# MoE slot-to-token list built on chip by matmul instead of through a DRAM scatter and read-back

A Trainium2 kernel in raw Bass, reviewed for correctness before it was run.

## The reference

~~~python
import jax, jax.numpy as jnp
from jax import lax
import numpy as np
D_MODEL = 1024
BATCH = 1
SEQ = 256
DEPTH = 2
HEAD_DIM = 64
N_Q_HEADS = 8
N_KV_HEADS = 2
GQA_GROUP = N_Q_HEADS // N_KV_HEADS
ATTN_WIDTH = N_Q_HEADS * HEAD_DIM
KV_WIDTH = N_KV_HEADS * HEAD_DIM
WINDOW = 128
BLOCK = 128
CONV_WIDTH = D_MODEL - ATTN_WIDTH
CONV_KERNEL = 31
IN_PROJ_WIDTH = ATTN_WIDTH + 2 * KV_WIDTH + 2 * CONV_WIDTH
D_FF_DENSE = 2816
N_EXPERTS = 8
TOP_K = 2
D_FF_EXPERT = 3584
N_DENSE = (DEPTH + 1) // 2
N_MOE = DEPTH // 2
NORM_EPS = 1e-6
kernel_name = "hybrid_swa_sink_conformer_moe"
def rms_norm(x, g):
    xf = x.astype(jnp.float32)
    y = xf * lax.rsqrt(jnp.mean(xf * xf, axis=-1, keepdims=True) + NORM_EPS)
    return (y * g.astype(jnp.float32)).astype(x.dtype)
def layer_norm(x, g, b):
    xf = x.astype(jnp.float32)
    mu = jnp.mean(xf, axis=-1, keepdims=True)
    var = jnp.mean(jnp.square(xf - mu), axis=-1, keepdims=True)
    y = (xf - mu) * lax.rsqrt(var + NORM_EPS)
    return (y * g.astype(jnp.float32) + b.astype(jnp.float32)).astype(x.dtype)
def alibi_slopes():
    h = jnp.arange(1, N_Q_HEADS + 1, dtype=jnp.float32)
    return jnp.exp2(-8.0 * h / N_Q_HEADS)
def sliding_window_attention(q, k, v, sinks):
    B, S = q.shape[0], q.shape[1]
    nb = S // BLOCK
    qb = q.reshape(B, nb, BLOCK, N_KV_HEADS, GQA_GROUP, HEAD_DIM)
    def band(t):
        t = t.reshape(B, nb, BLOCK, N_KV_HEADS, HEAD_DIM)
        prev = jnp.pad(t, ((0, 0), (1, 0), (0, 0), (0, 0), (0, 0)))[:, :-1]
        return jnp.concatenate([prev, t], axis=2)
    kb, vb = band(k), band(v)
    scores = jnp.einsum('bnqkgd,bnskd->bnkgqs', qb, kb,
                        preferred_element_type=jnp.float32) * (HEAD_DIM ** -0.5)
    dist = (jnp.arange(BLOCK)[:, None] + BLOCK) - jnp.arange(2 * BLOCK)[None, :]
    valid = (dist >= 0) & (dist < WINDOW)
    first_blk_pad = (jnp.arange(nb)[:, None, None] == 0) & (jnp.arange(2 * BLOCK) < BLOCK)[None, None, :]
    valid = valid[None] & ~first_blk_pad
    slopes = alibi_slopes().reshape(N_KV_HEADS, GQA_GROUP)
    scores = scores - slopes[:, :, None, None] * dist.astype(jnp.float32)
    scores = jnp.where(valid[None, :, None, None], scores, -jnp.inf)
    sink = jnp.broadcast_to(sinks.astype(jnp.float32).reshape(N_KV_HEADS, GQA_GROUP, 1, 1),
                            scores.shape[:-1] + (1,))
    probs = jax.nn.softmax(jnp.concatenate([scores, sink], axis=-1), axis=-1)[..., :-1]
    out = jnp.einsum('bnkgqs,bnskd->bnqkgd', probs.astype(v.dtype), vb)
    return out.reshape(B, S, ATTN_WIDTH)
def conformer_conv(u, gate, w_dw, b_dw, ln_g, ln_b):
    h = u * jax.nn.sigmoid(gate)
    hp = jnp.pad(h, ((0, 0), (CONV_KERNEL - 1, 0), (0, 0)))
    h = lax.conv_general_dilated(hp, w_dw[:, None, :].astype(h.dtype), window_strides=(1,),
                                 padding='VALID', dimension_numbers=('NWC', 'WIO', 'NWC'),
                                 feature_group_count=CONV_WIDTH) + b_dw
    h = layer_norm(h, ln_g, ln_b)
    return jax.nn.silu(h)
def dense_swiglu(h, w_gate, w_up, w_down):
    return (jax.nn.silu(h @ w_gate) * (h @ w_up)) @ w_down
def moe_swiglu(h, w_router, w_gate, w_up, w_down):
    B, S, D = h.shape
    t = h.reshape(-1, D)
    logits = (t @ w_router).astype(jnp.float32)
    top_v, top_i = lax.top_k(logits, TOP_K)
    top_w = jax.nn.softmax(top_v, axis=-1)
    combine = jnp.sum(jax.nn.one_hot(top_i, N_EXPERTS, dtype=jnp.float32) * top_w[..., None], axis=1)
    out = jnp.zeros_like(t)
    for e in range(N_EXPERTS):
        y = (jax.nn.silu(t @ w_gate[e]) * (t @ w_up[e])) @ w_down[e]
        out = out + combine[:, e:e + 1].astype(t.dtype) * y
    return out.reshape(B, S, D)
def setup_inputs(seed: int = 0) -> dict:
    key = jax.random.key(seed)
    ks = jax.random.split(key, 24)
    f32 = jnp.float32
    nrm = lambda k, shape, scale: jax.random.normal(k, shape, f32) * scale
    return {
        "x": nrm(ks[0], (BATCH, SEQ, D_MODEL), 1.0),
        "attn_norm_g": 1.0 + nrm(ks[1], (DEPTH, D_MODEL), 0.02),
        "w_in": nrm(ks[2], (DEPTH, D_MODEL, IN_PROJ_WIDTH), D_MODEL ** -0.5),
        "q_norm_g": 1.0 + nrm(ks[3], (DEPTH, HEAD_DIM), 0.02),
        "k_norm_g": 1.0 + nrm(ks[4], (DEPTH, HEAD_DIM), 0.02),
        "sinks": nrm(ks[5], (DEPTH, N_Q_HEADS), 0.5),
        "conv_w": nrm(ks[6], (DEPTH, CONV_KERNEL, CONV_WIDTH), CONV_KERNEL ** -0.5),
        "conv_b": nrm(ks[7], (DEPTH, CONV_WIDTH), 0.02),
        "conv_ln_g": 1.0 + nrm(ks[8], (DEPTH, CONV_WIDTH), 0.02),
        "conv_ln_b": nrm(ks[9], (DEPTH, CONV_WIDTH), 0.02),
        "w_out": nrm(ks[10], (DEPTH, D_MODEL, D_MODEL), D_MODEL ** -0.5),
        "ffn_norm_g": 1.0 + nrm(ks[11], (DEPTH, D_MODEL), 0.02),
        "dense_w_gate": nrm(ks[12], (N_DENSE, D_MODEL, D_FF_DENSE), D_MODEL ** -0.5),
        "dense_w_up": nrm(ks[13], (N_DENSE, D_MODEL, D_FF_DENSE), D_MODEL ** -0.5),
        "dense_w_down": nrm(ks[14], (N_DENSE, D_FF_DENSE, D_MODEL), D_FF_DENSE ** -0.5),
        "w_router": nrm(ks[15], (N_MOE, D_MODEL, N_EXPERTS), D_MODEL ** -0.5),
        "moe_w_gate": nrm(ks[16], (N_MOE, N_EXPERTS, D_MODEL, D_FF_EXPERT), D_MODEL ** -0.5),
        "moe_w_up": nrm(ks[17], (N_MOE, N_EXPERTS, D_MODEL, D_FF_EXPERT), D_MODEL ** -0.5),
        "moe_w_down": nrm(ks[18], (N_MOE, N_EXPERTS, D_FF_EXPERT, D_MODEL), D_FF_EXPERT ** -0.5),
    }
def reference(x, attn_norm_g, w_in, q_norm_g, k_norm_g, sinks, conv_w, conv_b, conv_ln_g,
              conv_ln_b, w_out, ffn_norm_g, dense_w_gate, dense_w_up, dense_w_down,
              w_router, moe_w_gate, moe_w_up, moe_w_down):
    B, S, _ = x.shape
    o_k = ATTN_WIDTH
    o_v = o_k + KV_WIDTH
    o_c = o_v + KV_WIDTH
    o_g = o_c + CONV_WIDTH
    for layer in range(DEPTH):
        h = rms_norm(x, attn_norm_g[layer])
        proj = h @ w_in[layer]
        q = proj[..., :o_k].reshape(B, S, N_Q_HEADS, HEAD_DIM)
        k = proj[..., o_k:o_v].reshape(B, S, N_KV_HEADS, HEAD_DIM)
        v = proj[..., o_v:o_c].reshape(B, S, N_KV_HEADS, HEAD_DIM)
        q = rms_norm(q, q_norm_g[layer])
        k = rms_norm(k, k_norm_g[layer])
        attn_out = sliding_window_attention(q, k, v, sinks[layer])
        conv_out = conformer_conv(proj[..., o_c:o_g], proj[..., o_g:], conv_w[layer],
                                  conv_b[layer], conv_ln_g[layer], conv_ln_b[layer])
        x = x + jnp.concatenate([attn_out, conv_out], axis=-1) @ w_out[layer]
        h = rms_norm(x, ffn_norm_g[layer])
        if layer % 2 == 0:
            i = layer // 2
            x = x + dense_swiglu(h, dense_w_gate[i], dense_w_up[i], dense_w_down[i])
        else:
            i = layer // 2
            x = x + moe_swiglu(h, w_router[i], moe_w_gate[i], moe_w_up[i], moe_w_down[i])
    return x
_drawn_inputs = setup_inputs
def setup_inputs(seed=0):
    import zlib
    import numpy as np
    out = dict(_drawn_inputs(seed))
    spreads = {}
    factors = {'q_norm_g': 3.058, 'k_norm_g': 5.324, 'sinks': 2.879}
    for name, (base, spread) in spreads.items():
        noise = np.random.default_rng([zlib.crc32(name.encode()), seed]).standard_normal(out[name].shape)
        drawn = base * np.exp(spread * noise) if base else spread * noise
        out[name] = __import__('jax').numpy.asarray(drawn.astype(out[name].dtype))
    for name, factor in factors.items():
        out[name] = (out[name] * factor).astype(out[name].dtype)
    return out
~~~

## The kernel before

This version passed the check below.

Parts that the change does not touch are left out, as marked.

~~~python
from contextlib import ExitStack
import concourse.bass as bass
from concourse import mybir
F32 = mybir.dt.float32
F32R = mybir.dt.float32r
I32 = mybir.dt.int32
BF16 = mybir.dt.bfloat16
ALU = mybir.AluOpType
ACT = mybir.ActivationFunctionType
AX = mybir.AxisListType
P = 128
WINDOW = 128
RAW_RING = 6
PART_RING = 3
SLOT = 2048
TERMS = ((0, 0), (0, 1), (1, 0))
def hybrid_trunk(nc, x, attn_norm_g, w_in, q_norm_g, k_norm_g, sinks, conv_w, conv_b, conv_ln_g,
                 conv_ln_b, w_out, ffn_norm_g, dense_w_gate, dense_w_up, dense_w_down,
                 w_router, moe_w_gate, moe_w_up, moe_w_down, out):
    _, S, D = x.shape
    L, _, IN_W = w_in.shape
    HD = q_norm_g.shape[1]
    NH = sinks.shape[1]
    TAPS, CW = conv_w.shape[1], conv_w.shape[2]
    AW = NH * HD
    KVW = (IN_W - AW - 2 * CW) // 2
    NKV = KVW // HD
    DFF = dense_w_gate.shape[2]
    NE, EFF = moe_w_gate.shape[1], moe_w_gate.shape[3]
    NB = S // P
    KC = D // P
    CC = CW // P
    HP = NH // 2
    PAD = TAPS - 1
    QUAD = 32
    TG = (TAPS + 3) // 4
    CG = CW // QUAD
    REP = S + 4 * (TG - 1)
    PITCH = PAD + S + 2
    SPAN = PITCH + REP
    T1_BANK = (0, 1, 6, 7)
    CHANNEL_SLOT = {(0, 0): 0, (0, 1): 1, (1, 0): 2, (1, 1): 6}
    Q_SLOT, KV_SLOT, OUT_SLOT = 3, 5, 7
    PROB_BANK = (0, 6, 2)
    CONV_BANK = 4
    BY_BANK = (0, 2, 1, 3, 4, 6, 5, 7)
    EPS = 1e-6
    assert NB == 2 and KC == 8 and CC == 4 and HD == 64 and NKV == 2 and NH == 8 and L == 2
    FRONT_SLOTS = 11
    DG = DFF // 256
    EG = EFF // 512
    S_FRONT = [0, FRONT_SLOTS + 3 * DG]
    S_DENSE = FRONT_SLOTS
    S_MOE = S_FRONT[1] + FRONT_SLOTS
    PAIR = 6 * 2 * EG
    S_OVER = S_MOE + NE * EG * 6
    OVER = 6 * EG
    def at(i, per, const):
        return const if i is None else i * per + const
    with ExitStack() as ctx:
        def sb(name, shape, dt=F32):
            return ctx.enter_context(nc.sbuf_tensor(name, shape, dt))
        def sem(name):
            return ctx.enter_context(nc.semaphore(name))
# ... lines 65 to 105 left out
        tok_i = sb("tok_i", [P, NB], I32)
        slot_tok = sb("slot_tok", [P, NE], I32)
        base_e = sb("base_e", [P, NE])
        key_e = sb("key_e", [P, NE])
# ... lines 110 to 113 left out
        moved = sb("moved", [P, NE])
        pos_e = sb("pos_e", [P, NE])
        order_i = sb("order_i", [P, NE], I32)
        room = sb("room", [P, NE])
        is_last = sb("is_last", [P, NE])
        last_pos = sb("last_pos", [P, NB])
        last_s = sb("last_s", [P, 2, NB])
        base_ei = sb("base_ei", [P, NE], I32)
        tri8 = sb("tri8", [P, NE, NE])
        lg = sb("lg", [P, NB, NE])
        cmp_a = sb("cmp_a", [P, NB, NE, NE])
        rank = sb("rank", [P, NB, NE])
        selr = sb("selr", [P, 2, NB, NE])
        sel = sb("sel", [P, NB, NE], BF16)
        possel = sb("possel", [P, NB, NE])
        pos = sb("pos", [P, NB, NE])
        counts = sb("counts", [P, NB + 1, NE])
        exp_e = sb("exp_e", [P, NE])
        list_i = sb("list_i", [P, 2, NB], I32)
        place_a = sb("place_a", [P, NB, NE])
        place_b = sb("place_b", [P, 2, NB, NE])
        place_c = sb("place_c", [P, NE + 1, NE])
        tmp8 = sb("tmp8", [P, 2, NB, NE])
        top_l = sb("top_l", [P, 2, NB])
        top_w = sb("top_w", [P, 2, NB])
        zt = sb("zt", [P, NB])
        den = sb("den", [P, NB])
        row_d = sb("row_d", [P, NE])
        row_f = sb("row_f", [P, 2, NB])
        row_i = sb("row_i", [P, 2, NB], I32)
        late_i = sb("late_i", [P, 2, NB], I32)
        place_d = sb("place_d", [P, NB, NE])
        not_last = sb("not_last", [P, NE])
        last_w = sb("last_w", [P, NB])
        last_t = sb("last_t", [P, 2, NB])
        slot_of = sb("slot_of", [P, NB, P], F32R)
        over_f = sb("over_f", [P, NE])
        over_i = sb("over_i", [P, NE], I32)
        before_i = sb("before_i", [P, NE + 1], I32)
        before_f = sb("before_f", [P, NE + 1])
        ps = ctx.enter_context(nc.psum_tensor("ps", [P, 8, 512], F32))
        MAX_OVER = (2 * S) // (P + 1)
        h_dram = nc.dram_tensor("h_rows", (S, D + 8), F32, kind="Internal").ap()
        slot_dram = nc.dram_tensor("slot_tokens", (S * NE, 1), I32, kind="Internal").ap()
        y_dram = nc.dram_tensor("y_slots", ((NE - 1 + MAX_OVER) * P + 1, D), F32, kind="Internal").ap()
        zero_r = sb("zero_r", [P, P], F32R)
        CONST_LOADS = 16 * (3 + 4)
        GAIN = (0, L * KC, KC, L * KC + KC)
        DVE_CONSTS = 8
        ZERO_ROW = (NE - 1 + MAX_OVER) * P
        GATHER_AT = 4
        SMALL, HALF = NE - 2, P // 2
        FULL = [p for p in range(NE) if p != SMALL]
        ORDER = {p: n for n, p in enumerate(FULL)}
        FULLS = len(FULL)
        SMALL_AT = (4, 10, 17, 23, 30, 36, 43)
        STEPS = []
        for n, step in enumerate((p, g) for p in FULL for g in range(EG)):
            if n in SMALL_AT:
                STEPS.append((SMALL, SMALL_AT.index(n)))
            STEPS.append(step)
        SMALL_ROWS_AT = 2
        LAST_AT = STEPS.index((NE - 1, 0))
        SMALL_LAST = STEPS.index((SMALL, EG - 1))
        assert len(SMALL_AT) == EG and STEPS.index((SMALL, 0)) > SMALL_ROWS_AT + 1 and LAST_AT < SMALL_LAST
        small_rows = cat[0][:, 0:4, :].rearrange("p k t -> p (k t)").rearrange("p (k c) -> p k c", k=KC)
        small_act = cat[0][:, 4:6, :].rearrange("p k t -> p (k t)").rearrange("p (f c) -> p f c", f=4)
        hpad_f = hpad[:, :, :].rearrange("p c s -> p (c s)")
        lower = [hpad_f[0:HALF, m * 512:(m + 1) * 512] for m in range(2)]
        lower_y = cacc[:, :, :].rearrange("p c t -> p (c t)")[0:HALF, :]
        small_y = gnorm[0:HALF, 0, :]
        h_flat = h_td[:, :, :].rearrange("p b d -> p (b d)")
        sig = [t.rearrange("p (c t) -> p c t", c=2) for t in (h_flat[:, D:D + 2 * S], work_b[:, 512:512 + 2 * S])]
        q_n = work_b[:, 1024:1024 + NB * AW].rearrange("p (b n) -> p b n", b=NB)
        q_sq = h_flat[:, D:D + NB * AW].rearrange("p (b n) -> p b n", b=NB)
        ln_sq = h_flat[:, 0:CC * S].rearrange("p (c t) -> p c t", c=CC)
        ln_sd = h_flat[:, D:D + S]
        ln_r = h_flat[:, D + S:D + 2 * S]
        ln_total = [gnorm[:, 0, n * S:(n + 1) * S] for n in range(2)]
        ln_pairs = gnorm[:, 0, 2 * S:4 * S].rearrange("p (c t) -> p c t", c=2)
        k_sq = work_a[:, 0:NB * KVW].rearrange("p (b n) -> p b n", b=NB)
        kdup = work_a[:, 512:1024].rearrange("p (b g r d) -> p b g r d", b=NB, g=NKV, r=2)
# ... lines 196 to 202 left out
        VEC = 3 * L * CC
# ... lines 204 to 263 left out
        SECOND = ((0, 6), (6, 11), (11, 16))
# ... lines 265 to 308 left out
        zdiff_done = sem("zdiff_done")
        onehot_done = sem("onehot_done")
        over_ready = sem("over_ready")
        z_done = sem("z_done")
        counted = sem("counted")
        gathered = sem("gathered")
        tok_ready = sem("tok_ready")
        h_stored = sem("h_stored")
        lgT_ready = sem("lgT_ready")
        summed = sem("summed")
        counts_copied = sem("counts_copied")
        place_step = sem("place_step")
        list_cleared = sem("list_cleared")
        tokens_listed = sem("tokens_listed")
        list_read = sem("list_read")
        rows_read = sem("rows_read")
        rows_scaled = sem("rows_scaled")
        xg_high_done = sem("xg_high_done")
        xg_low_done = sem("xg_low_done")
        y_copied = sem("y_copied")
        y_stored = sem("y_stored")
        y_free = sem("y_free")
        zeros_stored = sem("zeros_stored")
        passes_ended = sem("passes_ended")
        order_ready = sem("order_ready")
        small_high_done = sem("small_high_done")
        small_low_done = sem("small_low_done")
# ... lines 336 to 362 left out
        VAL, GATE = AW + 2 * KVW, AW + 2 * KVW + CW
# ... lines 364 to 384 left out
        ROWS = [(b, r) for b in range(NB) for r in range(2)]
# ... lines 386 to 397 left out
        def _(sp):
# ... lines 399 to 452 left out
            def expert_steps(s, experts, following, i, per):
                groups = [(e, g) for e in experts for g in range(EG)]
                for n, (e, g) in enumerate(groups):
# ... lines 456 to 458 left out
                    down(s + 6 * n + (4 if after is not None else 0), e, g, i, per)
            def bcast(ap):
                return ap.partition_broadcast(P)
            def constants():
# ... lines 463 to 487 left out
            def expert_at(p):
                if p not in experts:
                    sp.wait_ge(order_ready, 1)
                    experts[p] = sp.value_load(order_i[0:1, p:p + 1], min_val=0, max_val=NE - 1)
                return experts[p]
# ... lines 493 to 505 left out
        def _(pool):
# ... lines 507 to 512 left out
            pool.memset(tri8[:, :, :], 1.0).then_inc(pool_consts, 1)
            pool.iota(iota_c[:, :].bitcast(I32), pattern=[[1, P]], base=1, channel_multiplier=0).then_inc(pool_consts, 1)
            pool.iota(base_ei[:, :], pattern=[[P, NE]], base=0, channel_multiplier=0).then_inc(pool_consts, 1)
            pool.iota(ndist[:, :].bitcast(I32), pattern=[[1, 2 * P]], base=-P, channel_multiplier=-1).then_inc(pool_consts, 1)
            pool.wait_ge(pool_consts, 5)
            pool.affine_select(out=tri[:, :], in_=tri[:, :], compare_op=ALU.is_ge, fill=0.0, base=-1,
                               pattern=[[1, P]], channel_multiplier=-1).then_inc(pool_consts, 1)
            pool.affine_select(out=tri8[:, :, :], in_=tri8[:, :, :], compare_op=ALU.is_ge, fill=0.0, base=-1,
                               pattern=[[1, NE], [-1, NE]], channel_multiplier=0).then_inc(pool_consts, 1)
            pool.tensor_copy(iota_c[:, :], iota_c[:, :].bitcast(I32)).then_inc(pool_consts, 1)
            pool.tensor_copy(base_e[:, :], base_ei[:, :]).then_inc(pool_consts, 1)
            pool.tensor_copy(ndist[:, :], ndist[:, :].bitcast(I32)).then_inc(pool_consts, 1)
            pool.wait_ge(pool_consts, 10)
            pool.affine_select(out=ndist[:, :], in_=ndist[:, :], compare_op=ALU.is_ge, fill=-1e30, base=P,
# ... lines 527 to 537 left out
            def conv(l):
# ... lines 539 to 543 left out
                for c in range(CC):
                    if c == 3:
                        pool.wait_ge(qk_ss_done, 2 * l + 1)
                    pool.tensor_tensor(wconv[c], mask[:, :].unsqueeze(1).unsqueeze(1).to_broadcast([P, TG, 4, QUAD]),
                                       taps[:, l, :, c, :].unsqueeze(3).to_broadcast([P, TG, 4, QUAD]), ALU.mult).then_inc(wconv_built, 1)
                pool.wait_ge(glu_done, 2 * l + 2)
                for n in range(*SECOND[1]):
# ... lines 551 to 555 left out
            def link(ins):
                steps[0] += 1
                ins.then_inc(place_step, 1)
                pool.wait_ge(place_step, steps[0])
            def add_up(total, t):
                for n in (4, 2):
                    link(pool.tensor_tensor(t[..., 0:n], t[..., 0:n], t[..., n:2 * n], ALU.add))
                link(pool.tensor_tensor(total, t[..., 0], t[..., 1], ALU.add))
            def list_tokens():
                pool.wait_ge(ranked, 1)
                for r in range(2):
                    link(pool.tensor_tensor(tmp8[:, r], selr[:, r], lg[:, :, :], ALU.mult))
                add_up(top_l[:, :, :], tmp8)
                link(pool.tensor_tensor(zt[:, :], top_l[:, 1], top_l[:, 0], ALU.subtract))
                pool.tensor_tensor(zt[:, :], zt[:, :], rstd[:, 3, :], ALU.mult).then_inc(zdiff_done, 1)
                pool.wait_ge(counts_copied, 1)
                pool.wait_ge(order_ready, 1)
                link(pool.tensor_scalar(place_a[:, :, :], counts[:, 0:NB, :], float(NE), None, ALU.mult))
                link(pool.tensor_tensor(place_a[:, :, :], place_a[:, :, :], pos_e[:, :].unsqueeze(1).to_broadcast([P, NB, NE]), ALU.add))
                for r in range(2):
                    link(pool.tensor_tensor(place_b[:, r], selr[:, r], place_a[:, :, :], ALU.mult))
                add_up(row_f[:, :, :], place_b)
                link(pool.tensor_copy(list_i[:, :, :], row_f[:, :, :]))
                pool.wait_ge(list_cleared, 16)
                for b in range(NB):
                    for r in range(2):
                        pool.indirect_dma_start(out=slot_dram[:, :], out_offset=bass.IndirectOffsetOnAxis(ap=list_i[:, r, b:b + 1], axis=0),
                                                in_=tok_i[:, b:b + 1], in_offset=None).then_inc(tokens_listed, 16)
                pool.wait_ge(tokens_listed, 16 * 2 * NB)
                pool.dma_start(slot_tok[:, :], slot_dram[0:NE * P, :].rearrange("(p e) o -> p (e o)", p=P)).then_inc(list_read, 16)
                pool.wait_ge(list_read, 16)
            def place():
                link(pool.tensor_scalar(room[:, :], is_small[:, :], float(HALF - P), float(P), ALU.mult, ALU.add))
                link(pool.tensor_tensor(over_f[:, :], counts[:, NB, :], room[:, :], ALU.subtract))
                link(pool.tensor_scalar(over_f[:, :], over_f[:, :], 0.0, None, ALU.is_gt))
                link(pool.tensor_copy(over_i[:, :], over_f[:, :]))
                link(pool.tensor_copy(place_c[:, NE, :], over_f[:, :]))
                link(pool.tensor_tensor(place_c[:, 0:NE, :], tri8[:, :, :], over_f[:, :].unsqueeze(1).to_broadcast([P, NE, NE]), ALU.mult))
                add_up(before_f[:, :], place_c)
                pool.tensor_copy(before_i[:, :], before_f[:, :]).then_inc(over_ready, 1)
                link(pool.tensor_scalar(base_e[:, :], pos_e[:, :], float(P), None, ALU.mult))
                link(pool.tensor_scalar(row_d[:, :], before_f[:, 0:NE], float(P), float(P * (NE - 1)), ALU.mult, ALU.add))
                link(pool.tensor_tensor(row_d[:, :], row_d[:, :], room[:, :], ALU.subtract))
                link(pool.tensor_tensor(row_d[:, :], row_d[:, :], base_e[:, :], ALU.subtract))
                room_b = room[:, :].unsqueeze(1).to_broadcast([P, NB, NE])
                base = base_e[:, :].unsqueeze(1).to_broadcast([P, NB, NE])
                link(pool.tensor_tensor(place_a[:, :, :], counts[:, 0:NB, :], base, ALU.add))
                link(pool.tensor_scalar(place_a[:, :, :], place_a[:, :, :], float(-ZERO_ROW), None, ALU.add))
                link(pool.tensor_scalar(not_last[:, :], pos_e[:, :], float(NE - 1), None, ALU.is_lt))
                link(pool.tensor_tensor(place_d[:, :, :], counts[:, 0:NB, :], room_b, ALU.subtract))
                link(pool.tensor_scalar(place_d[:, :, :], place_d[:, :, :], 0.0, None, ALU.is_lt))
                link(pool.tensor_tensor(place_d[:, :, :], place_d[:, :, :], not_last[:, :].unsqueeze(1).to_broadcast([P, NB, NE]), ALU.mult))
                link(pool.tensor_tensor(place_d[:, :, :], place_d[:, :, :], place_a[:, :, :], ALU.mult))
                pick(row_i, place_d)
                link(pool.tensor_tensor(place_a[:, :, :], place_a[:, :, :], row_d[:, :].unsqueeze(1).to_broadcast([P, NB, NE]), ALU.add))
                link(pool.tensor_tensor(place_d[:, :, :], counts[:, 0:NB, :], room_b, ALU.subtract))
                link(pool.tensor_scalar(place_d[:, :, :], place_d[:, :, :], 0.0, None, ALU.is_ge))
# ... lines 613 to 622 left out
                for b in range(NB):
                    pool.tensor_scalar(onehot[:, b, NE - 1], iota_c[:, :], last_pos[:, b:b + 1], None, ALU.is_equal).then_inc(last_onehot, 1)
            def pick(rows, t):
                for r in range(2):
                    link(pool.tensor_tensor(place_b[:, r], selr[:, r], t[:, :, :], ALU.mult))
                add_up(row_f[:, :, :], place_b)
                link(pool.tensor_scalar(row_f[:, :, :], row_f[:, :, :], float(ZERO_ROW), None, ALU.add))
                link(pool.tensor_copy(rows[:, :, :], row_f[:, :, :]))
            conv(0)
            pool.memset(ones_b[:, :], 1.0).then_inc(rank_tiles, 1)
            pool.tensor_scalar(tie8[:, :, :], tri8[:, :, :], -(2.0 ** -126), None, ALU.mult).then_inc(rank_tiles, 1)
            pool.wait_ge(sinks_loaded, 16 * 3)
            pool.wait_ge(gain_ready, 1)
            pool.tensor_tensor(wr[:, :, 0:NE], wr[:, :, 0:NE], gcols[:, GAIN[3]:GAIN[3] + KC].unsqueeze(2).to_broadcast([P, KC, NE]), ALU.mult).then_inc(router_scaled, 1)
            pool.wait_ge(cat_low_done, 4)
            pool.memset(cacc[:, :, :], 0.0).then_inc(pool_consts, 1)
            pool.wait_ge(pool_consts, 13)
            pool.dma_start(y_dram[ZERO_ROW:ZERO_ROW + 1, :], cacc[0:1, :, :].rearrange("p c t -> p (c t)")).then_inc(zeros_stored, 16)
            for m in range(MAX_OVER):
                pool.dma_start(y_dram[(NE - 1 + m) * P:(NE + m) * P, :], cacc[:, :, :].rearrange("p c t -> p (c t)")).then_inc(zeros_stored, 16)
            pool.dma_start(y_dram[SMALL * P + HALF:(SMALL + 1) * P, :], cacc[HALF:P, :, :].rearrange("p c t -> p (c t)")).then_inc(zeros_stored, 16)
            pool.wait_ge(zeros_stored, 16 * (MAX_OVER + 2))
            pool.iota(tok_i[:, :], pattern=[[P, NB]], base=0, channel_multiplier=1).then_inc(tok_ready, 1)
            pool.wait_ge(tok_ready, 1)
            pool.tensor_scalar(exp_e[:, :], base_e[:, :], 1.0 / P, None, ALU.mult).then_inc(tok_ready, 1)
            pool.memset(slot_tok[:, :], 0).then_inc(tok_ready, 1)
            pool.wait_ge(tok_ready, 3)
            pool.tensor_scalar(to_small[:, :], exp_e[:, :], -1.0, float(SMALL), ALU.mult, ALU.add).then_inc(tok_ready, 1)
            pool.tensor_copy(key_e[:, :], exp_e[:, :]).then_inc(tok_ready, 1)
            pool.wait_ge(tok_ready, 5)
            pool.memset(key_e[:, 0:1], 1e6).then_inc(tok_ready, 1)
            pool.wait_ge(tok_ready, 6)
            pool.dma_start(slot_dram[0:NE * P, :].rearrange("(p e) o -> p (e o)", p=P), slot_tok[:, :]).then_inc(list_cleared, 16)
            conv(1)
            for b in range(NB):
                pool.wait_ge(x_added, 10 + 2 * b)
                pool.dma_start(h_dram[b * P:(b + 1) * P, 0:D], xr[:, b, :]).then_inc(h_stored, 16)
            pool.wait_ge(rstd_done, 1)
            for b in range(NB):
                pool.dma_start(h_dram[b * P:(b + 1) * P, D:D + 8], row_factor[:, b, :]).then_inc(h_stored, 16)
            list_tokens()
            pool.wait_ge(h_stored, 16 * 2 * NB)
            def fetch(p):
                if p != SMALL:
                    pool.wait_ge(gathered, 2 * ORDER[p] + 1)
                pool.indirect_dma_start(out=fetched_rows, out_offset=None, in_=h_dram[:, :],
                                        in_offset=bass.IndirectOffsetOnAxis(ap=slot_tok[:, p:p + 1], axis=0)).then_inc(rows_read, 16)
            def store(m, copied, stored):
                pool.wait_ge(y_copied, copied)
                pool.dma_start(y_dram[bass.ds(m * P, P), :], y_sb).then_inc(y_stored, 16)
                pool.wait_ge(y_stored, stored * 16)
                pool.sem_inc(y_free, 1)
            def fetch_rows(rows, done, fetched):
                for n, (b, r) in enumerate(ROWS):
                    if done + n:
                        pool.wait_ge(combined, done + n)
                    pool.indirect_dma_start(out=xrows[:, :], out_offset=None, in_=y_dram[:, :],
                                            in_offset=bass.IndirectOffsetOnAxis(ap=rows[:, r, b:b + 1], axis=0)).then_inc(fetched, 16)
            fetch(SMALL)
            fetch(FULL[1])
# ... lines 683 to 695 left out
        def _(act):
# ... lines 697 to 769 left out
            def conv_copy(l, c):
                act.wait_ge(conv_done, CC * l + c // 2 * 2 + 2)
                act.activation(cacc[:, c, :], ps[:, CONV_BANK + c // 2, c % 2 * S:(c % 2 + 1) * S], ACT.Identity, bias=pcol[:, 0, l, c:c + 1]).then_inc(conv_copied, 1)
            tables = [0]
            def load_table(function):
                tables[0] += 1
                act.activation(warm[:, tables[0] - 1:tables[0]], eps_t[:, :], function)
            def front(l):
# ... lines 778 to 843 left out
                act.wait_ge(ln_step, 2 * l + 1)
                act.activation(ln_sq, cacc[:, :, :], ACT.Square).then_inc(ln_sq_done, 1)
                attended(1)
                act.wait_ge(ln_sum, 2 * l + 2)
# ... lines 848 to 850 left out
                for c in range(CC):
                    act.activation(cacc[:, c, :], cacc[:, c, :], ACT.Silu, scale=pcol[:, 1, l, c:c + 1],
                                   bias=pcol[:, 2, l, c:c + 1]).then_inc(silu_c, 1)
                    if c % 2:
                        act.wait_ge(silu_c, CC * l + c + 1)
                        act.activation(cat[0][:, CC + c - 1:CC + c + 1, :], cacc[:, c - 1:c + 1, :], ACT.Copy).then_inc(cat_high_done, 1)
                high(b + 10)
                load_table(ACT.Sqrt)
# ... lines 859 to 995 left out
        def _(dve):
# ... lines 997 to 1027 left out
            HALVES = [(b, slice(h * D // 2, (h + 1) * D // 2)) for b in range(NB) for h in range(2)]
# ... lines 1029 to 1101 left out
            def normalise(l, t):
# ... lines 1103 to 1105 left out
                dve.tensor_tensor(scores[t][:, :, 0:n], scores[t][:, :, 0:n],
                                  pinv[:, t, :].unsqueeze(2).to_broadcast([P, NH, n]), ALU.mult).then_inc(probs_done, 1)
            def front(l):
                b = S_FRONT[l]
# ... lines 1110 to 1153 left out
                dve.tensor_tensor(q_n.rearrange("p b (h d) -> p b h d", d=HD), ps[:, 0:2, :].rearrange("p b (h d) -> p b h d", d=HD),
                                  qkr_b[:, :, 0:NH].unsqueeze(3).to_broadcast([P, NB, NH, HD]), ALU.mult).then_inc(qk_ready, 1)
                low(b + 8)
                scale_gate(1)
# ... lines 1158 to 1173 left out
                dve.wait_ge(conv_copied, CC * l + 4)
                dve.tensor_tensor(ln_total[0], ln_total[0], cacc[:, 3, :], ALU.add).then_inc(ln_added, 1)
                attended_low(0)
                dve.wait_ge(ln_sum, 2 * l + 1)
                dve.tensor_tensor(cacc[:, :, :], cacc[:, :, :], ps[:, 1, 0:S].unsqueeze(1).to_broadcast([P, CC, S]), ALU.subtract).then_inc(ln_step, 1)
                dve.wait_ge(ln_sq_done, l + 1)
                link(dve.tensor_tensor(ln_pairs, ln_sq[:, 0:2, :], ln_sq[:, 2:4, :], ALU.add))
# ... lines 1181 to 1183 left out
                link(dve.reciprocal(ln_r, ln_sd))
                dve.tensor_tensor(cacc[:, :, :], cacc[:, :, :], ln_r.unsqueeze(1).to_broadcast([P, CC, S]), ALU.mult).then_inc(ln_step, 1)
                for c in range(0, CC, 2):
                    dve.wait_ge(cat_high_done, 4 * l + 3 + c // 2)
                    dve.tensor_tensor(cat[1][:, CC + c:CC + c + 2, :], cacc[:, c:c + 2, :], cat[0][:, CC + c:CC + c + 2, :], ALU.subtract).then_inc(cat_low_done, 1)
                low(b + 10)
            def route():
# ... lines 1191 to 1200 left out
                def place_block(b):
# ... lines 1202 to 1205 left out
                    dve.scalar_tensor_tensor(out=onehot[:, b, 0], in0=iota_c[:, :], scalar=possel[:, b, 0:1],
                                             in1=rstd[:, 3, b:b + 1].to_broadcast([P, P]), op0=ALU.is_equal, op1=ALU.mult).then_inc(onehot_done, 1)
                dve.wait_ge(rank_tiles, 2)
                read_logits(0)
# ... lines 1210 to 1216 left out
                for r in range(2):
                    link(dve.tensor_scalar(selr[:, r], rank[:, :, :], float(r), None, ALU.is_equal))
                dve.sem_inc(ranked, 1)
                dve.tensor_copy(row_factor[:, :, :], rstd[:, 3, :].unsqueeze(2).to_broadcast([P, NB, 8])).then_inc(rstd_done, 1)
                dve.tensor_copy(counts[:, 0, :], ps[:, 4, 0:NE])
                dve.tensor_copy(counts[:, 1:NB + 1, :], ps[:, 7, 0:2 * NE].rearrange("p (b e) -> p b e", b=NB)).then_inc(counts_copied, 1)
            def first_low():
                for n, k in enumerate(BY_BANK):
# ... lines 1225 to 1227 left out
                dve.wait_ge(first_low_done, KC)
                dve.sem_inc(xg_low_done, 2)
            def find_order():
                dve.wait_ge(counts_copied, 1)
                dve.wait_ge(tok_ready, 6)
                link(dve.scalar_tensor_tensor(out=key[:, :], in0=counts[:, NB, :], scalar=float(NE), in1=key_e[:, :], op0=ALU.mult, op1=ALU.add))
                link(dve.tensor_reduce(least[:, 0:1], key[:, :], AX.X, ALU.min))
                link(dve.tensor_scalar(is_small[:, :], key[:, :], least[:, 0:1], None, ALU.is_equal))
                link(dve.tensor_tensor(moved[:, :], is_small[:, :], to_small[:, :], ALU.mult))
                link(dve.tensor_tensor(pos_e[:, :], exp_e[:, :], moved[:, :], ALU.add))
                link(dve.tensor_reduce(least[:, 1:2], moved[:, :], AX.X, ALU.add))
                link(dve.tensor_tensor(pos_e[:, SMALL:SMALL + 1], pos_e[:, SMALL:SMALL + 1], least[:, 1:2], ALU.subtract))
                dve.tensor_copy(order_i[:, :], pos_e[:, :]).then_inc(order_ready, 1)
            def weigh():
                dve.wait_ge(z_done, 1)
                link(dve.tensor_scalar(den[:, :], zt[:, :], 1.0, None, ALU.add))
                link(dve.reciprocal(top_w[:, 0], den[:, :]))
                link(dve.tensor_tensor(top_w[:, 1], zt[:, :], top_w[:, 0], ALU.mult))
                dve.wait_ge(last_ready, 1)
                link(dve.tensor_tensor(last_t[:, :, :], last_s[:, :, :], top_w[:, :, :], ALU.mult))
                link(dve.tensor_tensor(last_w[:, :], last_t[:, 0], last_t[:, 1], ALU.add))
            def combine(n, fetched):
                b, r = ROWS[n]
                dve.wait_ge(fetched, 16 * (n + 1))
                if fetched is late_fetched or n:
# ... lines 1253 to 1395 left out
            low(S_MOE)
            norm_for_routing()
            route()
            low(S_MOE + 2)
            first_low()
            find_order()
            low(S_MOE + 3)
            low(S_MOE + 4)
            low(S_MOE + 5)
            dve.wait_ge(w_used, S_MOE + 4)
            dve.wait_ge(silu_done, DG + 1)
            dve.tensor_tensor(prod_t, ps[:, 1, :], silu_t, ALU.mult).then_inc(prod_done, 1)
            n_passes = expert_steps()
            def one_pass(e, m):
                dve.tensor_tensor(pos[:, :, :], possel[:, :, :], room[:, :].unsqueeze(1).to_broadcast([P, NB, NE]), ALU.subtract).then_inc(shifted, 1)
                dve.wait_ge(shifted, m + 1)
                for b in range(NB):
                    dve.tensor_tensor(onehot[:, b], iota_c[:, :].unsqueeze(1).to_broadcast([P, NE, P]),
                                      pos[:, b, :].unsqueeze(2).to_broadcast([P, NE, P]), ALU.is_equal).then_inc(onehot_done, 1)
                for j in range(3):
                    low(S_OVER + j, m, OVER)
                gather_low(m, 1, FULLS)
                low(S_OVER + 3, m, OVER)
                low(S_OVER + 4, m, OVER)
                dve.wait_ge(w_used, at(m, OVER, S_OVER + 4))
# ... lines 1421 to 1429 left out
        def _(pe):
            def mm(out_, lhsT, rhs, start, stop=False):
                return pe.matmul(out_, lhsT, rhs, start=start, stop=stop, skip_group_check=True)
            def terms(out_, tokens, tidx, weights, widx, start, stop, weights_move=True):
# ... lines 1434 to 1494 left out
            def front(l):
# ... lines 1496 to 1589 left out
                pe.wait_ge(ln_added, 2 * l + 1)
                mm(ps[:, 1, 0:S], mean_w[:, :], ln_total[0], True, True).then_inc(ln_sum, 1)
                def project(j, blocks=range(NB)):
                    w = slot(b + OUT_SLOT + j, 2)
# ... lines 1594 to 1608 left out
                pe.wait_ge(ln_added, 2 * l + 2)
                mm(ps[:, 1, S:2 * S], mean_w[:, :], ln_total[1], True, True).then_inc(ln_sum, 1)
                project(1, (0,))
                pe.wait_ge(cat_low_done, 4 * l + 2)
# ... lines 1613 to 1641 left out
            def gather_first(b, ns):
                pe.wait_ge(onehot_done, b + 1)
                for n in ns:
                    for k in (4 * (n // 2) + n % 2, 4 * (n // 2) + n % 2 + 2):
                        last = mm(first_rows(k), xr[:, b, k * P:(k + 1) * P], onehot[:, b, 0, :], k % 4 < 2 and b == 0, b == 1)
                    if b == NB - 1:
                        last.then_inc(first_gathered, 1)
            def gather(i, per, e, e_reg):
                for j in range(2):
                    for k in range(4):
                        for b in range(NB):
                            last = mm(ps[:, (3, 6)[j], k * P:(k + 1) * P], h_td[:, b, (4 * j + k) * P:(4 * j + k + 1) * P],
                                      onehot[:, b, e_reg, :], k == 0 and b == 0, b == 1)
                    last.then_inc(gathered, 1)
            def turn_small_rows():
                pe.wait_ge(rows_scaled, 1)
                for k in range(KC):
                    last = pe.transpose(ps[:, 3, k * HALF:(k + 1) * HALF], xrows[0:HALF, k * P:(k + 1) * P], ident[0:HALF, 0:HALF])
                last.then_inc(gathered, 1)
            def turn_rows(n, j):
                pe.wait_ge(rows_scaled, n + 1)
                pe.wait_ge(xg_low_done, 2 * n + j)
                for k in range(4):
                    last = pe.transpose(ps[:, 3, k * P:(k + 1) * P], xrows[:, (4 * j + k) * P:(4 * j + k + 1) * P], ident[:, :])
                last.then_inc(gathered, 1)
            def arriving_rows(j, w):
                for a, ns in ((0, range(2)), (1, range(1))):
                    for m in range(4):
                        k = BY_BANK[4 * j + m] - 4 * j
                        pe.wait_ge((first_high_done, first_low_done)[a], 4 * j + m + 1)
                        for n in ns:
                            last = mm(ps[:, 0, :], xg[a][:, 4 * j + k, 0, :], w[n][:, k, :], (a, j, m, n) == (0, 0, 0, 0), (a, j, m) == (1, 1, 3))
                return last
            def gate_up(s, r, i, per, arriving=False, ms=range(2)):
# ... lines 1676 to 1853 left out
            pe.wait_ge(lgT_ready, 1)
            mm(ps[:, 0, 0:NE], lgT[:, 0:P], mask[:, 0:NE], True, True).then_inc(summed, 1)
            mm(ps[:, 5, 0:NE], lgT[:, P:S], mask[:, 0:NE], True)
            pe.wait_ge(hT_plain_done, 6)
            for k in range(4, KC):
                last = mm(ps[:, 5, 0:NE], hT_plain[:, k, P:S], wr[:, k, 0:NE], False, k == KC - 1)
            last.then_inc(summed, 1)
            fill(3, 7)
            pe.wait_ge(pool_consts, 12)
            pe.wait_ge(rank_tiles, 1)
            pe.wait_ge(sel_done, 1)
            mm(ps[:, 4, 0:NE], tri[:, :], sel[:, 0, :], True, True).then_inc(counted, 1)
            fill(3, 7)
            gather_first(0, range(2))
            pe.wait_ge(sel_done, 2)
            mm(ps[:, 7, 0:NE], tri[:, :], sel[:, 1, :], True)
            mm(ps[:, 7, 0:NE], ones_b[:, :], sel[:, 0, :], False, True)
            mm(ps[:, 7, NE:2 * NE], ones_b[:, :], sel[:, 0, :], False)
            mm(ps[:, 7, NE:2 * NE], ones_b[:, :], sel[:, 1, :], False, True).then_inc(counted, 1)
            gather_first(0, range(2, 4))
            gather_first(1, range(4))
            pe.sem_inc(gathered, 2)
            gate_up(S_MOE, 0, None, 0, arriving=True)
            pe.wait_ge(silu_done, DG + 1)
            gate_up(S_MOE + 4, 0, None, 0, ms=(0,))
            pe.wait_ge(prod_done, DG + 1)
            turn_act()
            gate_up(S_MOE + 4, 0, None, 0, ms=(1,))
            n_passes = expert_steps()
            def one_pass(e, m):
                pe.wait_ge(combined, 8)
                pe.wait_ge(onehot_done, at(m, 2, 4))
                gather(m, 1, FULLS, e)
                pe.wait_ge(silu_done, at(m, EG, DG + NE * EG))
                pe.wait_ge(prod_done, at(m, EG, DG + NE * EG))
                pe.wait_ge(xg_low_done, at(m, 2, 2 * (FULLS + 1)))
# ... lines 1890 to 1894 left out
_INS = ["x", "attn_norm_g", "w_in", "q_norm_g", "k_norm_g", "sinks", "conv_w", "conv_b", "conv_ln_g", "conv_ln_b", "w_out",
        "ffn_norm_g", "dense_w_gate", "dense_w_up", "dense_w_down", "w_router", "moe_w_gate", "moe_w_up", "moe_w_down"]
def kernel(**inputs):
# ... lines 1898 to 1902 left out
    for name in _INS:
        a = np.ascontiguousarray(inputs[name])
        arrays[f"in_{name}"] = a
        args.append(nc.dram_tensor(f"in_{name}", a.shape, mybir.dt.from_np(a.dtype), kind="ExternalInput").ap())
    args.append(nc.dram_tensor("out", inputs["x"].shape, F32, kind="ExternalOutput").ap())
# ... lines 1908 to 1911 left out
~~~

## The change

The table of which token fills each expert slot was made by four indirect DMAs into `slot_dram`, followed by a read back into `slot_tok`. The new version builds it on chip. The Vector engine makes a one-hot of slot positions (`taken`), GpSimd makes token numbers placed in the expert's column (`tok_at`), and sixteen small bf16 matmuls sum their products into a PSUM bank. One copy then converts the result to the int32 table that the row fetches use, which removes several dependent DMA round trips from the routing path.

~~~diff
--- before.py
+++ after.py
@@ -128,9 +128,10 @@
         possel = sb("possel", [P, NB, NE])
         pos = sb("pos", [P, NB, NE])
         counts = sb("counts", [P, NB + 1, NE])
         exp_e = sb("exp_e", [P, NE])
-        list_i = sb("list_i", [P, 2, NB], I32)
+        tok_f = sb("tok_f", [P, NB])
+        tok_at = sb("tok_at", [P, NB, NE, NE], BF16)
         place_a = sb("place_a", [P, NB, NE])
         place_b = sb("place_b", [P, 2, NB, NE])
         place_c = sb("place_c", [P, NE + 1, NE])
         tmp8 = sb("tmp8", [P, 2, NB, NE])
@@ -153,9 +154,8 @@
         before_f = sb("before_f", [P, NE + 1])
         ps = ctx.enter_context(nc.psum_tensor("ps", [P, 8, 512], F32))
         MAX_OVER = (2 * S) // (P + 1)
         h_dram = nc.dram_tensor("h_rows", (S, D + 8), F32, kind="Internal").ap()
-        slot_dram = nc.dram_tensor("slot_tokens", (S * NE, 1), I32, kind="Internal").ap()
         y_dram = nc.dram_tensor("y_slots", ((NE - 1 + MAX_OVER) * P + 1, D), F32, kind="Internal").ap()
         zero_r = sb("zero_r", [P, P], F32R)
         CONST_LOADS = 16 * (3 + 4)
         GAIN = (0, L * KC, KC, L * KC + KC)
@@ -179,8 +179,10 @@
         small_rows = cat[0][:, 0:4, :].rearrange("p k t -> p (k t)").rearrange("p (k c) -> p k c", k=KC)
         small_act = cat[0][:, 4:6, :].rearrange("p k t -> p (k t)").rearrange("p (f c) -> p f c", f=4)
         hpad_f = hpad[:, :, :].rearrange("p c s -> p (c s)")
         lower = [hpad_f[0:HALF, m * 512:(m + 1) * 512] for m in range(2)]
+        is_at = cmp_a[:, 0]
+        taken = cacc[:, :, :].rearrange("p c t -> p (c t)").bitcast(BF16).rearrange("p (b e c) -> p b e c", b=NB, e=NE)
         lower_y = cacc[:, :, :].rearrange("p c t -> p (c t)")[0:HALF, :]
         small_y = gnorm[0:HALF, 0, :]
         h_flat = h_td[:, :, :].rearrange("p b d -> p (b d)")
         sig = [t.rearrange("p (c t) -> p c t", c=2) for t in (h_flat[:, D:D + 2 * S], work_b[:, 512:512 + 2 * S])]
@@ -317,11 +319,12 @@
         lgT_ready = sem("lgT_ready")
         summed = sem("summed")
         counts_copied = sem("counts_copied")
         place_step = sem("place_step")
-        list_cleared = sem("list_cleared")
+        taken_done = sem("taken_done")
+        tok_at_done = sem("tok_at_done")
         tokens_listed = sem("tokens_listed")
-        list_read = sem("list_read")
+        list_ready = sem("list_ready")
         rows_read = sem("rows_read")
         rows_scaled = sem("rows_scaled")
         xg_high_done = sem("xg_high_done")
         xg_low_done = sem("xg_low_done")
@@ -569,22 +572,10 @@
                 link(pool.tensor_tensor(zt[:, :], top_l[:, 1], top_l[:, 0], ALU.subtract))
                 pool.tensor_tensor(zt[:, :], zt[:, :], rstd[:, 3, :], ALU.mult).then_inc(zdiff_done, 1)
                 pool.wait_ge(counts_copied, 1)
                 pool.wait_ge(order_ready, 1)
-                link(pool.tensor_scalar(place_a[:, :, :], counts[:, 0:NB, :], float(NE), None, ALU.mult))
-                link(pool.tensor_tensor(place_a[:, :, :], place_a[:, :, :], pos_e[:, :].unsqueeze(1).to_broadcast([P, NB, NE]), ALU.add))
-                for r in range(2):
-                    link(pool.tensor_tensor(place_b[:, r], selr[:, r], place_a[:, :, :], ALU.mult))
-                add_up(row_f[:, :, :], place_b)
-                link(pool.tensor_copy(list_i[:, :, :], row_f[:, :, :]))
-                pool.wait_ge(list_cleared, 16)
                 for b in range(NB):
-                    for r in range(2):
-                        pool.indirect_dma_start(out=slot_dram[:, :], out_offset=bass.IndirectOffsetOnAxis(ap=list_i[:, r, b:b + 1], axis=0),
-                                                in_=tok_i[:, b:b + 1], in_offset=None).then_inc(tokens_listed, 16)
-                pool.wait_ge(tokens_listed, 16 * 2 * NB)
-                pool.dma_start(slot_tok[:, :], slot_dram[0:NE * P, :].rearrange("(p e) o -> p (e o)", p=P)).then_inc(list_read, 16)
-                pool.wait_ge(list_read, 16)
+                    pool.tensor_scalar(tok_at[:, b], is_at, tok_f[:, b:b + 1], None, ALU.mult).then_inc(tok_at_done, 1)
             def place():
                 link(pool.tensor_scalar(room[:, :], is_small[:, :], float(HALF - P), float(P), ALU.mult, ALU.add))
                 link(pool.tensor_tensor(over_f[:, :], counts[:, NB, :], room[:, :], ALU.subtract))
                 link(pool.tensor_scalar(over_f[:, :], over_f[:, :], 0.0, None, ALU.is_gt))
@@ -644,16 +635,15 @@
             pool.wait_ge(zeros_stored, 16 * (MAX_OVER + 2))
             pool.iota(tok_i[:, :], pattern=[[P, NB]], base=0, channel_multiplier=1).then_inc(tok_ready, 1)
             pool.wait_ge(tok_ready, 1)
             pool.tensor_scalar(exp_e[:, :], base_e[:, :], 1.0 / P, None, ALU.mult).then_inc(tok_ready, 1)
-            pool.memset(slot_tok[:, :], 0).then_inc(tok_ready, 1)
+            pool.tensor_copy(tok_f[:, :], tok_i[:, :]).then_inc(tok_ready, 1)
             pool.wait_ge(tok_ready, 3)
             pool.tensor_scalar(to_small[:, :], exp_e[:, :], -1.0, float(SMALL), ALU.mult, ALU.add).then_inc(tok_ready, 1)
             pool.tensor_copy(key_e[:, :], exp_e[:, :]).then_inc(tok_ready, 1)
             pool.wait_ge(tok_ready, 5)
             pool.memset(key_e[:, 0:1], 1e6).then_inc(tok_ready, 1)
             pool.wait_ge(tok_ready, 6)
-            pool.dma_start(slot_dram[0:NE * P, :].rearrange("(p e) o -> p (e o)", p=P), slot_tok[:, :]).then_inc(list_cleared, 16)
             conv(1)
             for b in range(NB):
                 pool.wait_ge(x_added, 10 + 2 * b)
                 pool.dma_start(h_dram[b * P:(b + 1) * P, 0:D], xr[:, b, :]).then_inc(h_stored, 16)
@@ -661,8 +651,9 @@
             for b in range(NB):
                 pool.dma_start(h_dram[b * P:(b + 1) * P, D:D + 8], row_factor[:, b, :]).then_inc(h_stored, 16)
             list_tokens()
             pool.wait_ge(h_stored, 16 * 2 * NB)
+            pool.wait_ge(list_ready, 1)
             def fetch(p):
                 if p != SMALL:
                     pool.wait_ge(gathered, 2 * ORDER[p] + 1)
                 pool.indirect_dma_start(out=fetched_rows, out_offset=None, in_=h_dram[:, :],
@@ -1236,9 +1227,14 @@
                 link(dve.tensor_tensor(moved[:, :], is_small[:, :], to_small[:, :], ALU.mult))
                 link(dve.tensor_tensor(pos_e[:, :], exp_e[:, :], moved[:, :], ALU.add))
                 link(dve.tensor_reduce(least[:, 1:2], moved[:, :], AX.X, ALU.add))
                 link(dve.tensor_tensor(pos_e[:, SMALL:SMALL + 1], pos_e[:, SMALL:SMALL + 1], least[:, 1:2], ALU.subtract))
-                dve.tensor_copy(order_i[:, :], pos_e[:, :]).then_inc(order_ready, 1)
+                link(dve.tensor_copy(order_i[:, :], pos_e[:, :]))
+                dve.tensor_tensor(is_at, pos_e[:, :].unsqueeze(2).to_broadcast([P, NE, NE]),
+                                  exp_e[:, :].unsqueeze(1).to_broadcast([P, NE, NE]), ALU.is_equal).then_inc(order_ready, 1)
+                for b in range(NB):
+                    dve.tensor_tensor(taken[:, b], iota_c[:, :].unsqueeze(1).to_broadcast([P, NE, P]),
+                                      possel[:, b, :].unsqueeze(2).to_broadcast([P, NE, P]), ALU.is_equal).then_inc(taken_done, 1)
             def weigh():
                 dve.wait_ge(z_done, 1)
                 link(dve.tensor_scalar(den[:, :], zt[:, :], 1.0, None, ALU.add))
                 link(dve.reciprocal(top_w[:, 0], den[:, :]))
@@ -1404,8 +1400,10 @@
             low(S_MOE + 5)
             dve.wait_ge(w_used, S_MOE + 4)
             dve.wait_ge(silu_done, DG + 1)
             dve.tensor_tensor(prod_t, ps[:, 1, :], silu_t, ALU.mult).then_inc(prod_done, 1)
+            dve.wait_ge(tokens_listed, 1)
+            dve.tensor_copy(slot_tok[:, :], ps[:, 3, 0:NE]).then_inc(list_ready, 1)
             n_passes = expert_steps()
             def one_pass(e, m):
                 dve.tensor_tensor(pos[:, :, :], possel[:, :, :], room[:, :].unsqueeze(1).to_broadcast([P, NB, NE]), ALU.subtract).then_inc(shifted, 1)
                 dve.wait_ge(shifted, m + 1)
@@ -1652,8 +1650,15 @@
                         for b in range(NB):
                             last = mm(ps[:, (3, 6)[j], k * P:(k + 1) * P], h_td[:, b, (4 * j + k) * P:(4 * j + k + 1) * P],
                                       onehot[:, b, e_reg, :], k == 0 and b == 0, b == 1)
                     last.then_inc(gathered, 1)
+            def list_tokens():
+                pe.wait_ge(taken_done, NB)
+                pe.wait_ge(tok_at_done, NB)
+                for b in range(NB):
+                    for e in range(NE):
+                        last = mm(ps[:, 3, 0:NE], taken[:, b, e, :], tok_at[:, b, e, :], (b, e) == (0, 0), (b, e) == (NB - 1, NE - 1))
+                last.then_inc(tokens_listed, 1)
             def turn_small_rows():
                 pe.wait_ge(rows_scaled, 1)
                 for k in range(KC):
                     last = pe.transpose(ps[:, 3, k * HALF:(k + 1) * HALF], xrows[0:HALF, k * P:(k + 1) * P], ident[0:HALF, 0:HALF])
@@ -1873,8 +1878,9 @@
             gather_first(0, range(2, 4))
             gather_first(1, range(4))
             pe.sem_inc(gathered, 2)
             gate_up(S_MOE, 0, None, 0, arriving=True)
+            list_tokens()
             pe.wait_ge(silu_done, DG + 1)
             gate_up(S_MOE + 4, 0, None, 0, ms=(0,))
             pe.wait_ge(prod_done, DG + 1)
             turn_act()
~~~

## The check

The check is the build for the chip, then a run in the instruction-level simulator with its race detector on. The run must end, and the outputs must be finite and agree with the reference within bounds. The ways it can end:

A. it passes
B. a data race: two accesses to the same memory (SBUF, PSUM or DRAM) that nothing orders, a PSUM bank conflict among them
C. a semaphore race: a wait that different increments can meet, or an increment or clear that is not ordered with a wait and can change what the wait sees
D. deadlock or hang: instructions wait on each other for ever, whether the build finds the cycle, the simulator stops, or the run times out
E. NaN or inf turns up in an output or on the way
F. wrong values: finite, but they differ from the reference by more than the check allows
G. a read of memory that was never written or still holds another tile's data, or an access out of bounds
H. the build refuses the kernel: no space, an operand or instruction that the hardware rules do not allow, or a check of the builder such as low-precision accumulation
I. the chip stops the program with an error

## The review, before the run

**Arithmetic.** The list matmul gives `slot_tok[c, p] = sum taken[t,b,e,c] * tok_at[t,b,e,p]`.
- `iota_c` starts at 1 (`base=1`). Existing code compares it with `possel`, and `one_pass` subtracts `room` from `possel`. So `possel` is the 1-based slot and 0 when unselected, and unselected entries match nothing.
- Positions above 128 match nothing, which leaves overflow to `one_pass` as before.
- `pos_e` swaps two experts, so `is_at` is a permutation and each (slot, column) receives at most one token. Empty slots sum to 0, which is what the old memset gave.
- Token numbers are at most 255, exact in bf16. The accumulation is fp32 and the int32 conversion is exact.

**Shapes.** `cacc` holds 4·256 fp32, which is 2048 bf16 = 2·8·128, so `taken` fits exactly. This needs `.bitcast(BF16)` to double the last dimension, since the only other bitcasts shown keep the element size. `cmp_a[:, 0]` is `[P, 8, 8]`. Each matmul is 128×128 by 128×8 into eight fp32 columns, and both operands are bf16.

**`cacc` reuse.** Its last layer-1 readers are ACT's copy into `cat[0]`, which DVE waits for through `cat_high_done`, and DVE's own subtraction. The zero-store DMAs were waited for through `zeros_stored`. The later user is `lower_y`, in the small pass. That pass needs rows fetched after `list_ready`, which follows `tokens_listed` and so PE's last read of `taken`.

**`cmp_a` reuse.** Ranking is finished, with linked DVE steps after it, before `find_order` writes `is_at`. Pool reads it after `order_ready`, which the `is_at` instruction now raises. `order_i` keeps its guarantee because its copy is linked before that instruction issues.

**PSUM bank 3.** `gather_first` may use this bank.
- PE reaches `list_tokens()` only after the arriving `gate_up`, whose waits run to `4 * j + m + 1` = 8 on both `first_high_done` and `first_low_done`. All readers of the first rows are therefore done.
- The next visible writers are `turn_small_rows` and `turn_rows`. Their first write waits for `rows_scaled`, which depends on `fetch(SMALL)`, then `list_ready`, then DVE's read of the bank.
- The `gate_up(S_MOE + 4)` calls in between appear to use banks 0 and 1. The body of `turn_act` is not shown. `turn_rows` guards bank 3 only with `xg_low_done`, which implies the bank is not shared with `turn_act`.
- The start flag is set only on (0, 0), and no other group is open in the bank.

**Semaphore counts.**
- `taken_done` gets 2 from DVE and is waited at 2. `tok_at_done` gets 2 from Pool and is waited at 2.
- `tokens_listed` and `list_ready` each get one increment against a wait for 1.
- `tok_ready` still reaches 6, because the `tok_f` copy replaces the memset as one increment. That copy waits for the iota through `tok_ready` 1.
- Nothing here repeats in a loop.

**Deadlock.**
- DVE issues `find_order` before `low(S_MOE+3)`, and it needs only its own counts and Pool's early constants.
- Pool's `tok_at` needs `order_ready` and nothing from PE's list.
- PE's `gate_up(S_MOE)` frees its weight slots before `list_tokens`, so DVE's later `low` calls and its `w_used` wait can finish.
- DVE waits for `tokens_listed` only after `prod_done`, and PE does not need that product before listing.
- A cycle would arise if ACT waited for fetched rows before its first MoE SiLU. ACT's row handling starts at step 2 (`SMALL_ROWS_AT`), so this is unlikely.

**Row fetch.** `fetch(SMALL)` now starts after DVE's first product, which is later in the dependency order than before. Aliases of the fetched rows are no less protected. `slot_tok` is fully written, and Pool waits for it. `place()` rewrites `place_a`, `place_b` and `row_f` before reading them, so the removed writes are not missed.

**Space.** SBUF grows by about 256 bytes per partition (`tok_at`), and there is one more semaphore in total.

Least trusted: the size-changing view `taken` over `cacc`, together with the added SBUF. Next is bank 3, because some of its users are not shown.

Chances: A 82%, B 5%, C 1%, D 3%, E 1%, F 2%, G 1%, H 4%, I 1%.

Forecast: A

## The result

The version passed the check. It also gave the right result on a Trainium2 chip.

## Which parts matter

Each of these was run through the same check:

- the change without its part at lines 1240 to 1408 (from `dve.tensor_copy(order_i[:, :], pos_e[:, :]).then_inc(order_ready, 1)`) of the kernel before: deadlocked ("DeadlockException: Deadlock detected! / simulate(): machine quiescent with 12 timeline(s) still parked — deadlock: /   core 0 I-2199: parked on SemWait { wait: SyncWait { sync_type: semaphore, id: 210, ant_name: Some("list_ready"), wait_mode: sem_ge_imm, wait_value: Some(1), wait_reg: None }, receive_overhead_ns: 8 }")

## Why

**Who releases the row fetches.** In Pool's code order, `list_tokens()` and the wait on `h_stored` come first, then `pool.wait_ge(list_ready, 1)`, then `fetch(SMALL)`. The holder is DVE: after its first MoE product it runs `dve.wait_ge(tokens_listed, 1)` and then the copy ending in `.then_inc(list_ready, 1)`. The run without the DVE parts decides that these are needed. It deadlocked with a timeline parked on a wait for `list_ready` to reach 1, because the only increment printed had gone. That run also drops the `taken_done` increments, so PE's `pe.wait_ge(taken_done, NB)` had no printed source either. The printed message does not name that wait.

**No cycle in the full version.** DVE runs `find_order()` before `low(S_MOE + 3)`, so `taken_done` reaches 2 without PE's list. Pool raises `tok_at_done` to 2 after `order_ready`. PE lists before `pe.wait_ge(prod_done, DG + 1)`, and DVE waits for `tokens_listed` only after raising `prod_done`. Moving the DVE wait before `find_order()` would close a cycle (not run).

**`is_at` over `cmp_a`.** Pool reads it after `pool.wait_ge(order_ready, 1)`. The change moves `order_ready` from the `order_i` copy to the `is_at` instruction, and puts the copy inside `link(...)`. One increment therefore covers both results. Leaving it on the copy would let Pool read `is_at` with nothing ordering it (not run).

**`taken` over `cacc`.** DVE waits for ACT's last layer-1 copies through `dve.wait_ge(cat_high_done, 4 * l + 3 + c // 2)`, and its own last read precedes `find_order()`. Pool waited for the zero stores before `conv(1)`. The sizes agree: 1024 fp32 are 2048 bf16, which is 2·8·128.

**PSUM bank 3.** `arriving_rows` waits up to 8 on both `first_high_done` and `first_low_done` before `list_tokens()`, so the counted readers of the first rows have finished. Afterwards `turn_small_rows` and `turn_rows` wait for `rows_scaled`. If the scaling follows the row fetch, as the names say, those writes come after `list_ready` and so after DVE's read.

Only `(b, e) == (0, 0)` starts the group. By the Trainium skill's PSUM page, a start clears the written bits of the whole bank in the quadrants it touches, and its matmul overwrites. A start at each `b` would lose every token of block 0, leaving zeros in its slots (not run).

**Numbers.** Tokens are at most 255, which bf16 holds exactly. The line that fills `possel` is left out; the older one-hots compare it with `iota_c`, whose `base=1` fits slots counted from 1, so an unselected 0 matches nothing. `is_at` is a permutation, so with distinct positions inside an expert each slot of each column gets at most one token. Empty slots sum to 0, as the old memset gave. Positions above 128 match nothing and stay with `one_pass`.

**Counts.** The `tok_f` copy takes the place of the `slot_tok` memset as one increment, so `tok_ready` still reaches 6.

**Not settled.** The left-out run removes both DVE parts together and says nothing of bank 3, the start flag or the aliases. Bodies such as `turn_act` and `expert_steps` are left out above. For them the evidence is the pass with the race detector on and the right result on the chip, not a line. Whether those runs entered `one_pass` is not shown.

## On a chip

The version also gave the right result on a Trainium2 chip, so no list error showed in the output there for the inputs and timing of that run. The hazard here would be a PE write meeting DVE's read of bank 3: the Trainium skill's PSUM page says such a collision is not arbitrated, raises an error and mostly gives the reader wrong data. The printed `tokens_listed` wait guards against it for the list matmuls, and `list_ready` for the turned rows if the scaling follows the fetch; for PE code that is left out there is the race detector's pass, and nothing shown measures other timings.

## The review in hindsight

The forecast of A was right. Its main support was following each reused memory to the waits before and after its new write. That covers `cacc` through `cat_high_done`, `cmp_a` through the linked DVE steps and `order_ready`, and bank 3 through the two waits to 8 and then `list_ready`. The deadlock paragraph also checked both sides of `prod_done`: a cycle there would need PE to wait for it before listing and DVE to wait for `tokens_listed` before raising it, and neither is so.

One step was weak. The review wrote that "`turn_rows` guards bank 3 only with `xg_low_done`, which implies the bank is not shared with `turn_act`". The printed function also has `pe.wait_ge(rows_scaled, n + 1)`, as the review itself had said just before, and a guard in one function does not prove which bank another uses. The pass does not rest on that step: the race detector ran over the real `turn_act`. The review did list bank 3 among its least trusted places.

## What to carry to other kernels

When a DRAM round trip is replaced by an on-chip product, trace each new semaphore from its producers to its consumers. The run with the DVE parts left out, which removed the producers of `taken_done` and `list_ready`, shows that missing producers stop the machine. When a semaphore moves to a later instruction, check that everything it used to announce is still complete by then. When a busy PSUM bank is borrowed, find the wait that frees it and the wait that holds off its next writer, check that no other accumulation group is open in that bank and its quadrants, and then set the start flag on the first matmul of the group and on no later one.
